# A change to a kernel

A Trainium2 kernel in Tile. Each change is traced through the code before it is run; then its result is given, and at the end why.

## The inputs

From the reference program:

~~~python
D_MODEL = 1024
BATCH = 1
SEQ = 256
DEPTH = 2
GRID_W = 64
CTX_LEN = 256
HEAD_DIM = 64
ROPE_BASE = 10000.0
NORM_EPS = 1e-6
NEG_INF = -1e30
Q_BLOCK = 128
DIFF_HEADS = 4
DIFF_WIDTH = DIFF_HEADS * 2 * HEAD_DIM
NA_HEADS = 8
NA_WIDTH = NA_HEADS * HEAD_DIM
NA_MAX_ROWS = 8
NA_COLS = 16
AB_Q_COLS = DIFF_WIDTH + NA_WIDTH
AB_IN = 3 * DIFF_WIDTH + 3 * NA_WIDTH
AB_OUT = DIFF_WIDTH + NA_WIDTH
GQA_HEADS = 16
GQA_KV_HEADS = 4
GQA_GROUP = GQA_HEADS // GQA_KV_HEADS
SWA_WINDOW = 128
C_Q_COLS = GQA_HEADS * HEAD_DIM
C_KV_COLS = GQA_KV_HEADS * HEAD_DIM
C_IN = C_Q_COLS + 2 * C_KV_COLS
FFN_HIDDEN = (8 * D_MODEL + 3 * 256 - 1) // (3 * 256) * 256
N_EVEN = (DEPTH + 1) // 2
N_ODD = DEPTH // 2
DEPTH_2 = 4
N_MIXERS = 3
MEM_LEN = 256
BLOCK = 128
ROPE_THETA = 10000.0
NEG = -1e30
LN_EPS = 1e-5
RMS_EPS = 1e-6
A_HEADS = 16
A_KV_HEADS = 4
A_HEAD_DIM = 64
A_WINDOW = 128
LRU_WIDTH = D_MODEL
LRU_BLOCKS = 4
LRU_BLOCK_W = LRU_WIDTH // LRU_BLOCKS
LRU_CONV = 4
LRU_C = 8.0
def setup_inputs(seed=0):
    out = dict(first_inputs(seed))
    for name, value in second_inputs(seed + 1).items():
        if name != "x":
            out[name + "_2"] = value
    return out
def setup_inputs(seed=0):
    import zlib
    import numpy as np
    out = dict(_drawn_inputs(seed))
    spreads = {}
    factors = {'norm_g': 8.0,
     'diff_lambda': 8.0,
     'diff_sub_g': 8.0,
     'na_rpb': 8.0,
     'attn_sinks': 8.0,
     'final_g': 5.481,
     'a_sinks_2': 7.629,
     'b_conv_b_2': 8.0,
     'b_b_rgate_2': 38.513,
     'b_b_igate_2': 8.0,
     'c_q_norm_2': 8.0,
     'c_kv_norm_2': 8.0,
     'f_conv_b_2': 8.0}
    for name, (base, spread) in spreads.items():
        noise = np.random.default_rng([zlib.crc32(name.encode()), seed]).standard_normal(out[name].shape)
        drawn = base * np.exp(spread * noise) if base else spread * noise
        out[name] = jnp.asarray(drawn.astype(out[name].dtype))
    for name, factor in factors.items():
        out[name] = (out[name] * factor).astype(out[name].dtype)
    return out
~~~

## The kernel

This version passes the check below. Parts that the changes do not touch are left out, as marked.

~~~python
# ... lines 1 to 4 stand in the diff
import concourse.tile as tile
from concourse import mybir
from concourse._compat import with_exitstack
F32 = mybir.dt.float32
F32R = mybir.dt.float32r
AF = mybir.ActivationFunctionType
ALU = mybir.AluOpType
AX = mybir.AxisListType
PSUM = bass.MemoryType.PSUM
DRAM = bass.MemoryType.DRAM
P = 128
D = 1024
S = 256
KD = D // P
CW = 2048
FF = 2816
NF = FF // P
HD = 64
# ... lines 23 to 32 left out
C_ROPE = 1024
# ... lines 34 to 46 left out
class Net:
    def __init__(self, tc, A, out):
        self.tc = tc
        self.nc = tc.nc
# ... lines 51 to 56 stand in the diff
        for t in range(2):
            ts = slice(t * P, (t + 1) * P)
            for ps, r in zip(banks, raws):
                for f in range(n):
                    for k in range(KD):
                        self.nc.tensor.matmul(ps[:, f * S + t * P : f * S + (t + 1) * P],
                                              r[:, k * n * P + f * P : k * n * P + (f + 1) * P], xv[:, k, ts],
                                              start=k == 0, stop=k == KD - 1)
    def raw(self, src, n=CW):
        r = self.wraw.tile([P, CW], F32, tag="raw", name="raw")
        self.nc.sync.dma_start(r[:, :n], src)
        return r
    def weights(self, src, n=CW):
        nc = self.nc
        r = self.raw(src, n)
        hi = self.whl.tile([P, CW], F32R, tag="whi", name="whi")
        lo = self.whl.tile([P, CW], F32R, tag="wlo", name="wlo")
        h = (n // 2 + 63) // 64 * 64
        for a, b in ((0, h), (h, n)):
            nc.scalar.activation(hi[:, a:b], r[:, a:b], AF.Copy)
            nc.vector.tensor_tensor(lo[:, a:b], r[:, a:b], hi[:, a:b].bitcast(F32), op=ALU.subtract)
        return hi, lo
    def mm3(self, out, l, r, start, stop):
        mm = self.nc.tensor.matmul
        mm(out, l[0], r[0], start=start, stop=False)
        mm(out, l[0], r[1], start=False, stop=False)
        mm(out, l[1], r[0], start=False, stop=stop)
    def copy(self, out, src, scale=None, act=None):
        nc = self.nc
        self.flip ^= 1
        if not act if act is not None else self.flip:
            if scale is None:
                nc.vector.tensor_copy(out, src)
            else:
                nc.vector.tensor_scalar(out, src, scale, None, op0=ALU.mult)
        else:
            nc.scalar.activation(out, src, AF.Copy, scale=1.0 if scale is None else scale)
    def split(self, src, hi, lo, scale=None):
        nc = self.nc
        if scale is None:
            nc.scalar.activation(hi, src, AF.Copy)
            nc.vector.tensor_tensor(lo, src, hi.bitcast(F32), op=ALU.subtract)
        else:
            nc.scalar.activation(hi, src, AF.Identity, scale=scale)
            nc.vector.scalar_tensor_tensor(lo, src, scale, hi.bitcast(F32), ALU.mult, ALU.subtract)
    def transpose(self, out, src):
        k = src.shape[0]
        self.nc.tensor.transpose(out, src, self.ident[:k, :k])
    def pair(self, tag, width):
        hi = self.tp.tile([P, KD, width], F32R, tag=tag + "h", name=tag + "h")
        lo = self.tp.tile([P, KD, width], F32R, tag=tag + "l", name=tag + "l")
        return hi, lo
# ... lines 109 to 114 left out
    def rms_rows(self, src, xn):
        nc = self.nc
        ss = self.sm.tile([P, 1], F32, tag="ss", name="ss")
        nc.scalar.activation(xn, src, AF.Square, accum_out=ss)
        rs = self.rstd(ss, 1.0 / D, RMS_EPS)
        nc.vector.tensor_scalar(xn, src, rs, None, op0=ALU.mult)
    def fm_rows(self, src, t, n, dst, xv, scale, bias):
        nc = self.nc
        ps = self.bank("to"[n])
# ... lines 124 to 127 left out
        else:
            for i in range(4):
                k = 4 * n + i
                p, o = ps[:, i * P : (i + 1) * P], xv[0][:, i, :]
                if i % 2:
                    nc.vector.tensor_scalar(o, p, scale[:, k : k + 1], bias[:, k : k + 1], op0=ALU.mult, op1=ALU.add)
                else:
                    nc.scalar.activation(o, p, AF.Identity, scale=scale[:, k : k + 1], bias=bias[:, k : k + 1])
        hi, lo = (d[:, 4 * n : 4 * n + 4, t * P : (t + 1) * P] for d in dst)
        nc.scalar.activation(hi, xv[0], AF.Copy)
# ... lines 138 to 144 stand in the diff
                    v = self.wk.tile([P, 4, P], F32, tag="w", bufs=4, name="xv")
# ... lines 146 to 151 stand in the diff
        c0 = C_ROPE + kind * 4 * HD + t * 2 * HD
        cos = self.cst[:, c0 : c0 + HD].unsqueeze(1).to_broadcast([P, h, HD])
        sin = self.cst[:, c0 + HD : c0 + 2 * HD]
        w = 16 if kind == 0 else 32
        nb = HD // (2 * w)
        t2 = self.wk.tile([P, 512], F32, tag="w", bufs=4, name="t2")
        s4 = src.rearrange("p (h b u w) -> p h b u w", b=nb, u=2, w=w)
        d4 = t2[:, :width].rearrange("p (h b u w) -> p h b u w", b=nb, u=2, w=w)
# ... lines 160 to 165 left out
                op=ALU.mult,
            )
        nc.vector.tensor_tensor(
# ... lines 169 to 175 stand in the diff
        self.ident = self.cst[:, C_ID : C_ID + P]
        self.fm = self.cp.tile([P, NFM], F32, name="fm")
# ... lines 178 to 183 stand in the diff
        self.nsink = self.cp.tile([P, 48], F32, name="nsink")
        nc.vector.tensor_scalar(self.nsink, sk, -1.0, None, op0=ALU.mult)
        lam = self.wk.tile([P, 4 * HD], F32, tag="v", name="lam")
        nc.sync.dma_start(lam, A["lam"].partition_broadcast(P))
        pr = self.wk.tile([P, 2, HD], F32, tag="v", name="pr")
        lv = lam.rearrange("p (a b d) -> p a b d", a=2, b=2)
        nc.vector.tensor_tensor(pr, lv[:, :, 0, :], lv[:, :, 1, :], op=ALU.mult)
        ls = self.sm.tile([P, 2], F32, tag="ls", name="ls", bufs=1)
        nc.vector.tensor_reduce(ls, pr, axis=AX.X, op=ALU.add)
        nc.scalar.activation(ls, ls, AF.Exp)
        self.lamv = self.cp.tile([P, 1], F32, name="lamv")
        nc.vector.tensor_tensor(self.lamv, ls[:, 0:1], ls[:, 1:2], op=ALU.subtract)
# ... lines 196 to 206 stand in the diff
        nc.scalar.activation(ab, lam2, AF.Abs)
        nc.scalar.activation(e, ab, AF.Exp, scale=-1.0)
        nc.vector.tensor_scalar(s, e, 2.0, None, op0=ALU.add)
# ... lines 210 to 213 left out
        for n in (15, 13, 11, 9, 7, 5, 3, 1):
            nc.vector.tensor_tensor(q, q, s2, op=ALU.mult)
            nc.vector.tensor_scalar(q, q, 1.0 / n, None, op0=ALU.add)
        nc.vector.tensor_tensor(q, q, s, op=ALU.mult)
        nc.vector.tensor_scalar(mx, lam2, -1.0, 0.0, op0=ALU.mult, op1=ALU.max)
# ... lines 219 to 229 stand in the diff
        self.mvd = self.dr.tile([P, 2, D], F32, name="mvd")
        for c in range(4):
            w = [x.rearrange("p (k n) -> p k n", k=KD) for x in self.weights(A["mem_k_w"][c])]
            ps = self.bank("a")
            for f in range(2):
                for k in range(KD):
                    self.mm3(ps[:, f * S : (f + 1) * S], [x[:, k, f * P : (f + 1) * P] for x in w],
                             (mh[:, k, :], ml[:, k, :]), k == 0, k == KD - 1)
# ... lines 238 to 256 stand in the diff
        self.nc.sync.dma_start(self.mk, self.mkd)
# ... lines 258 to 283 stand in the diff
        self.nc.vector.scalar_tensor_tensor(a, scale, 1.0, g, ALU.add, ALU.mult)
        return a
    def row(self, src, tag):
        g = self.gp.tile([P, D], F32, tag=tag, name=tag)
        self.nc.sync.dma_start(g, src.partition_broadcast(P))
        return g
    def pair_attn(self, q, k, nk, v, out, mask=None, bias=None, sink=None):
        nc = self.nc
        e = self.at.tile([P, 2, 512], F32, tag="e", name="e")
        sm = self.sm.tile([P, 2, 4], F32, tag="stat", name="stat")
# ... lines 294 to 322 left out
        for k0 in range(0, nkb, 2):
            kn = min(2, nkb - k0)
            ps = self.bank("t")
            pt = self.at.tile([P, 2, 2, P], F32, tag="pt", name="pt")
# ... lines 327 to 329 left out
                    self.transpose(ps[:, o : o + P], e[:, j, (k0 + i) * P : (k0 + i + 1) * P])
            self.copy(pt[:, :kn], ps[:, : kn * 2 * P].rearrange("p (i j q) -> p i j q", j=2, q=P))
            for i in range(kn):
# ... lines 333 to 345 stand in the diff
            w = chunk(c)
            ps = self.bank("a")
            pc = self.bank("a")
            for t in range(2):
                for k in range(KD):
                    self.mm3(ps[:, t * S : (t + 1) * S], [x[:, k, t * P : (t + 1) * P] for x in xT],
# ... lines 352 to 374 left out
        def rows(dst, c, half):
            w = chunk(c)
            for tt in range(0, 4, 2):
                ps = self.bank("a")
                for j in range(2):
                    t = tt + j
                    for k in range(KD):
                        self.mm3(ps[:, j * S : (j + 1) * S], [x[:, k, t * P : (t + 1) * P] for x in xT],
                                 [x[:, k, :] for x in w], k == 0, k == KD - 1)
# ... lines 384 to 403 stand in the diff
            for hp in range(4):
                bias = None
                if tt < 2:
                    bt = self.wk.tile([P, 2, S], F32, tag="w", bufs=4, name="nab")
                    nc.sync.dma_start(bt, A["na_bias"][hp, tt])
                    bias = lambda j, bt=bt: (0, bt[:, j, :])
                self.pair_attn(
                    lambda j: bq[HD * j : HD * (j + 1), hp, tt * P : (tt + 1) * P],
                    lambda j: bk[HD * j : HD * (j + 1), hp, c0 : c0 + nk],
                    nk,
                    lambda j, kb: bv[:, c0 // P + kb, hp * P + j * HD : hp * P + (j + 1) * HD],
# ... lines 415 to 423 stand in the diff
        nkb = nk // P
        for h in range(4):
            e = self.at.tile([P, 2, 512], F32, tag="e", name="e")
            sm = self.sm.tile([P, 2, 4], F32, tag="stat", name="stat")
            nm, su, rc = (sm[:, :, i] for i in range(3))
            for j in range(2):
                s = self.bank("s")
                hs = slice(HD * j, HD * (j + 1))
                nc.tensor.matmul(s[:, :nk], aq[hs, h, tt * P : (tt + 1) * P], ak[hs, h, c0 : c0 + nk],
# ... lines 433 to 451 left out
        for h in range(4):
            nc.scalar.activation(junk[:, h * P : (h + 1) * P], ops[:, h * P : (h + 1) * P], AF.Square,
                                 accum_out=ss[:, h : h + 1])
        rs = self.rstd(ss, 1.0 / P, RMS_EPS, 4, "rs4")
        on = self.wk.tile([P, 512], F32, tag="w", bufs=4, name="on")
        for h in range(4):
            nc.vector.tensor_scalar(on[:, h * P : (h + 1) * P], ops[:, h * P : (h + 1) * P], rs[:, h : h + 1],
                                    None, op0=ALU.mult)
        ps = self.bank("t")
        for h in range(4):
# ... lines 462 to 484 stand in the diff
        for gi, grp in enumerate(groups):
            hh = self.at.tile([P, 4, 512], F32R, tag="hh", name="hh")
            hl = self.at.tile([P, 4, 512], F32R, tag="hl", name="hl")
            for i, f in enumerate(grp):
                w = [x.rearrange("p (k u n) -> p k u n", k=KD, u=2) for x in self.weights(A["ffn_w13"][0, f])]
                ps = [self.bank("a") for _ in range(2)]
                for u in range(2):
                    for k in range(KD):
                        self.mm3(ps[u], [x[:, k, u, :] for x in w], [x[:, k, :] for x in xT], k == 0, k == KD - 1)
                sg = self.wk.tile([P, 512], F32, tag="w", bufs=4, name="sg")
# ... lines 495 to 500 stand in the diff
                for n in range(2):
                    ns = slice(n * 512, (n + 1) * 512)
                    ps = self.bank("s")
                    for i in range(len(grp)):
                        self.mm3(ps, [x[:, i, tt * P : (tt + 1) * P] for x in (hh, hl)],
                                 [x[:, i % 2, ns] for x in ws[i // 2]], i == 0, i == len(grp) - 1)
                    v = self.wk.tile([P, 512], F32, tag="w", bufs=4, name="v")
                    nc.vector.tensor_tensor(v, ps, gates[tt // 2][:, ns], op=ALU.mult)
                    nc.gpsimd.tensor_tensor(res[tt][:, ns], res[tt][:, ns], v, op=ALU.add)
    def gqa(self, xT, w_qkv, kind, sink, cT=None):
        nc = self.nc
        T = lambda n, shape, b=1: self.at.tile(shape, F32, tag=n, name=n, bufs=b)
        nkt = 4 if cT is not None else 2
        kT, v = T("kT", [P, 2, nkt * P]), T("gv", [P, nkt, S])
        oT = self.pair("T", S)
# ... lines 516 to 518 left out
        for kh in range(2):
            w = [x.rearrange("p (k n) -> p k n", k=4) for x in self.weights(w_qkv[0, kh])]
            for t in range(2):
                for k in range(4):
                    kk = 4 * kh + k
                    self.mm3(kv[t], [x[:, kk, t * P : (t + 1) * P] for x in xT], [x[:, k, :] for x in w],
                             kk == 0, kk == KD - 1)
            if cT is not None:
                for f in range(2):
                    for k in range(4):
                        kk = 4 * kh + k
                        self.mm3(pk[f][:, :S], [x[:, k, f * P : (f + 1) * P] for x in w],
                                 [x[:, kk, :] for x in cT], kk == 0, kk == KD - 1)
                for t in range(2):
                    for k in range(4):
                        kk = 4 * kh + k
# ... lines 535 to 549 left out
        def query(J):
            ps = [self.bank("a") for _ in range(2)]
            for kh in range(2):
                w = [x.rearrange("p (k n) -> p k n", k=4) for x in self.weights(w_qkv[1 + J, kh])]
                for t in range(2):
                    for k in range(4):
                        kk = 4 * kh + k
# ... lines 557 to 567 left out
        def attend(J, qT):
            hs = lambda j: slice(HD * j, HD * (j + 1))
            for t in range(2):
                ops = self.bank("o")
                ts = slice(t * P, (t + 1) * P)
                if cT is not None:
                    for g in range(4):
                        if t == 0:
                            bias = lambda j: (P, self.cst[:, C_MLE0 : C_MLE0 + P])
                        else:
                            bias = lambda j: (0, self.cst[:, C_GE0 : C_GE0 + P])
                        self.pair_attn(
                            lambda j: qT[hs(j), g, ts],
                            lambda j: kT[hs(j), J, :],
                            512,
                            lambda j, kb: v[:, kb, (2 * J + j) * HD : (2 * J + j + 1) * HD],
                            ops[:, g * P : (g + 1) * P],
# ... lines 585 to 590 stand in the diff
                self.split(ops.rearrange("p (g q) -> p g q", g=4), *(o[:, 4 * J : 4 * J + 4, ts] for o in oT))
        q0 = query(0)
        attend(0, q0)
        q1 = query(1)
        attend(1, q1)
        yield oT, [0, 1, 2, 3]
    def quad_attn(self, qT, kT, v, J, t, g, ops, sink):
        nc = self.nc
        nk = (t + 1) * P
        e = self.at.tile([P, 4, S], F32, tag="e", name="e")
        sm = self.sm.tile([P, 4, 4], F32, tag="stat4", name="stat4")
# ... lines 602 to 634 left out
    def project(self, parts, w_o, nch):
        acc = []
        def run(c, w, oT, t, ns=(0, 1)):
            for j in range(2):
                k = 2 * c + j
                for n in ns:
                    self.mm3(acc[t][n], [x[:, k, t * P : (t + 1) * P] for x in oT],
                             [x[:, j, n * 512 : (n + 1) * 512] for x in w], k == 0, k == 2 * nch - 1)
        late = []
        for oT, ready in parts:
            if not acc:
                acc = [[self.bank("a") for _ in range(2)] for _ in range(2)]
            for c in ready:
                w = [x.rearrange("p (k n) -> p k n", k=2) for x in self.weights(w_o[c])]
                if c < nch - 2:
                    for t in range(2):
                        run(c, w, oT, t)
                else:
                    late.append((c, w, oT))
        for t in range(2):
            for n in range(2):
                for c, w, oT in late:
                    run(c, w, oT, t, (n,))
        return acc
    def gated(self, acc, X, gate):
        nc = self.nc
        for t in range(2):
            for n in range(2):
                ns = slice(n * 512, (n + 1) * 512)
                v = self.wk.tile([P, 512], F32, tag="w", bufs=4, name="v")
                nc.vector.tensor_tensor(v, acc[t][n], gate[:, ns], op=ALU.mult)
                nc.vector.tensor_tensor(X[t][:, ns], X[t][:, ns], v, op=ALU.add)
    def layer_norm(self, acc, X, i, dst, xv, last=False):
        nc = self.nc
        g = self.row(self.A["ln_g"][i], "G")
        b = self.row(self.A["ln_b"][i], "B")
# ... lines 671 to 677 stand in the diff
                ns = slice(n * 512, (n + 1) * 512)
                nc.vector.scalar_tensor_tensor(r[:, ns], X[t][:, ns], ALPHA, acc[t][n], ALU.mult, ALU.add)
                nc.vector.bn_stats(st[:, n, :], r[:, ns])
            nc.vector.bn_aggr(mv, st.rearrange("p a b -> p (a b)"))
            rs = self.rstd(mv[:, 1:2], 1.0, LN_EPS)
            for n in range(2):
                ns = slice(n * 512, (n + 1) * 512)
                nc.vector.tensor_scalar(r[:, ns], r[:, ns], mv[:, 0:1], rs, op0=ALU.subtract, op1=ALU.mult)
# ... lines 686 to 692 left out
    def ffn(self, xT, xv, w_up, w_down, conv=None):
        nc = self.nc
        acc = [[self.bank("a") for _ in range(2)] for _ in range(2)]
# ... lines 696 to 699 left out
        def up(f):
# ... lines 701 to 726 left out
            hl = self.at.tile([P, S], F32R, tag="hl", name="hl")
            self.split(hf, hh, hl)
            hid[f] = (hh, hl)
        def down(c, w, t, ns=(0, 1)):
# ... lines 731 to 744 left out
        ws = {c: wd(c) for c in (nd - 2, nd - 1)}
# ... lines 746 to 750 left out
    def cross(self, xT, xv, w_q):
        nc = self.nc
        oT = self.pair("T", S)
# ... lines 754 to 765 left out
        for h in range(4):
# ... lines 767 to 775 left out
            sm = self.sm.tile([P, 2, 4], F32, tag="stat", name="stat")
# ... lines 777 to 799 left out
    def rglru(self, xT, xv):
        nc, A, fm = self.nc, self.A, self.fm
# ... lines 802 to 834 left out
        oT = self.pair("T", S)
        W = lambda n: self.at.tile([P, 2, S], F32, tag=n, name=n, bufs=1 if n == "R" else 2)
        for b in range(4):
            gates = []
# ... lines 839 to 866 left out
    def mla(self, xT):
        nc, A, fm = self.nc, self.A, self.fm
        T = lambda n, shape, dt=F32: self.at.tile(shape, dt, tag=n, name=n, bufs=1)
# ... lines 870 to 872 left out
        def down(src, width):
            ps = [self.bank("a") for _ in range(2)]
            for kh in range(2):
                w = [x[:, : 4 * width].rearrange("p (k n) -> p k n", k=4) for x in self.weights(src[kh], 4 * width)]
                for t in range(2):
                    for k in range(4):
                        kk = 4 * kh + k
# ... lines 880 to 894 left out
        ps = down(A["c_w_dkv"], 320)
# ... lines 896 to 903 left out
        ps = down(A["c_w_dq"], 384)
# ... lines 905 to 927 left out
        oT = self.pair("T", S)
        wk = [x.rearrange("p (k n) -> p k n", k=2) for x in self.weights(A["c_w_k"])]
        scale = 192.0**-0.5
        W = S + P
        for h in range(8):
# ... lines 933 to 945 left out
            cols = (slice(0, P), slice(P, W))
            for t in range(2):
                nk = (t + 1) * P
# ... lines 949 to 952 left out
            sm = self.sm.tile([P, 2, 4], F32, tag="stat", name="stat")
# ... lines 954 to 969 left out
            self.copy(pt, pp[:, :W])
# ... lines 971 to 973 left out
            self.split(po[:, :S], *(o[:, h, :] for o in oT))
            if h % 2:
                yield oT, [h // 2]
@with_exitstack
# ... lines 978 to 1064 stand in the diff
            elif i == 1:
                parts, w_o = net.rglru(xT, xv), A["b_w_o"]
            else:
                parts, w_o = net.mla(xT), A["c_w_o"]
# ... lines 1069 to 1079 stand in the diff
            net.layer_norm(acc, X, 3 * i + 2, xT, xv, last=i == 3)
def _cols(w, kt, n):
    K, N = w.shape
    a = w.reshape(K // (P * kt), kt, P, N // n, n)
    return a.transpose(3, 0, 2, 1, 4).reshape(N // n, K // (P * kt), P, kt * n)
def _rows(w, kt=2):
    K, N = w.shape
    return w.reshape(K // (P * kt), kt, P, N).transpose(0, 2, 1, 3).reshape(K // (P * kt), P, kt * N)
def _fm(v):
    return v.reshape(-1, P).T
def _tables():
# ... lines 1091 to 1103 left out
    ar = (t // 64).astype(f)[:, None] * inv
# ... lines 1105 to 1113 left out
        for tt in range(2):
# ... lines 1115 to 1127 left out
def _na_bias(rpb):
# ... lines 1129 to 1132 left out
    dr = r[None, :] - r[:, None] + 7
# ... lines 1134 to 1137 left out
def _layout(I):
# ... lines 1139 to 1153 left out
    o["lam"] = g("diff_lambda")[0].reshape(-1)
    o["final_g"] = g("final_g")
    o["ln_g"], o["ln_b"] = g("ln_g_2").reshape(12, D), g("ln_b_2").reshape(12, D)
# ... lines 1157 to 1169 stand in the diff
    o["ffn_w13"] = np.stack([_updown(g("ffn_w1")[i], g("ffn_w3")[i]) for i in range(2)])
    o["ffn_w2"] = np.stack([_rows(g("ffn_w2")[i]) for i in range(2)])
    o["a_w_qkv"] = np.stack([_qkv(g("a_w_qkv_2")[i]) for i in range(2)])
    o["a_w_o"] = np.stack([_heads_rows(g("a_w_o_2")[i]) for i in range(2)])
    wb = g("b_w_in_2")[0]
    o["b_w_in"] = _cols(np.concatenate([wb[:, D:], wb[:, :D]], 1), KD, S)[:, 0]
    for n, src in (("b_w_r", "b_w_rgate_2"), ("b_w_i", "b_w_igate_2")):
        o[n] = g(src)[0].reshape(4, 2, P, S).transpose(2, 0, 1, 3).reshape(P, CW)
# ... lines 1178 to 1184 left out
    wk = g("c_w_ukv_2")[0].reshape(S, 8, S)
# ... lines 1186 to 1194 left out
def build(arrays):
    import concourse.bacc as _bacc
    nc = _bacc.Bacc("TRN2", target_bir_lowering=False, num_devices=1)
    A = {
# ... lines 1199 to 1211 left out
~~~

## The check

Each version is built for the chip and then run in the instruction-level simulator with its race detector on. The run must end, and the outputs must be finite and agree with the reference within bounds. A version can fail by a data race, a semaphore race, a deadlock, NaN or inf, wrong values, a read of memory that it has not written, or a refusal by the build. The simulator fills memory that was never written with NaN and refuses most reads of bytes that still belong to an earlier tile. Tile gives a tile its slot at its first write; tiles of one tag take their slots in the order in which the code first writes them, while other ready work may be reordered; a deadlock over slots is found when the kernel is built. The race detector takes semaphore waits and drains, with what follows from them, as order. Queue order serves between TensorE's matmuls and transposes, except in the row-tile case below; on another engine it does not order a compute instruction's write after an earlier compute instruction's read, whatever the distance. It also counts as data races, when nothing orders them, two engines on one PSUM bank and 32-partition quadrant, reads included; two matmuls from different row tiles of one tiling mode into one bank and quadrant; and two Pool instructions in which different Q7 cores both read or both write the same 16 partitions, the cores being counted from each operand's start partition. A wait on an engine's compute instruction covers its earlier compute instructions. Most reads of SBUF or PSUM bytes last written under another tensor's name are refused, padding included.

## Change 1, to the kernel above

~~~diff
--- before.py
+++ after.py
@@ -1,4 +1,5 @@
 import math
+from collections import deque
 from contextlib import ExitStack
 import numpy as np
 import concourse.bass as bass
@@ -51,6 +52,17 @@
         self.A = A
         self.out = out
         self.flip = 0
+        self.work = deque()
+        self.mods = {}
+    def fill(self, n=1):
+        while n and self.work:
+            if next(self.work[0], None) is None:
+                self.work.popleft()
+            else:
+                n -= 1
+    def drain(self):
+        while self.work:
+            self.fill()
     def bank(self, tag):
         return self.psum.tile([P, 512], F32, tag=tag, name="bank" + tag, bufs=self.banks[tag])
     def fp32_groups(self, banks, raws, xv, n):
@@ -138,7 +150,7 @@
         nc.vector.tensor_tensor(lo, xv[0], hi.bitcast(F32), op=ALU.subtract)
     def modulated(self, src, dst, col, a, b, xv=None):
         for t in range(2):
-            xn = self.wk.tile([P, D], F32, tag="r", name="xn")
+            xn = self.rp.tile([P, D], F32, tag="r", name="xn")
             self.rms_rows(src[t], xn)
             for n in range(2):
                 if xv is None:
@@ -146,6 +158,22 @@
                 else:
                     v = xv[:, 4 * n : 4 * n + 4, t * P : (t + 1) * P]
                 self.fm_rows(xn[:, n * 512 : (n + 1) * 512], col // P + t, n, dst, [v], a, b)
+    def normed_rows(self, src, xv):
+        for t, x in enumerate(src):
+            xn = self.rp.tile([P, D], F32, tag="r", name="xn")
+            self.rms_rows(x, xn)
+            for n in range(2):
+                ps = self.bank("to"[n])
+                for i in range(4):
+                    self.transpose(ps[:, i * P : (i + 1) * P], xn[:, n * 512 + i * P : n * 512 + (i + 1) * P])
+                self.copy(xv[:, 4 * n : 4 * n + 4, t * P : (t + 1) * P], ps.rearrange("p (k q) -> p k q", k=4))
+    def scaled(self, xv, dst, cols, a, b):
+        nc = self.nc
+        for k in range(KD):
+            x = xv[:, k, cols]
+            nc.vector.tensor_scalar(x, x, a[:, k : k + 1], b[:, k : k + 1], op0=ALU.mult, op1=ALU.add)
+            nc.scalar.activation(dst[0][:, k, cols], x, AF.Copy)
+            nc.vector.tensor_tensor(dst[1][:, k, cols], x, dst[0][:, k, cols].bitcast(F32), op=ALU.subtract)
     def rope(self, dst, src, width, kind, t):
         nc = self.nc
         h = width // HD
@@ -169,7 +197,14 @@
             dst.rearrange("p (h d) -> p h d", d=HD), src.rearrange("p (h d) -> p h d", d=HD), cos, op=ALU.mult
         )
         nc.gpsimd.tensor_tensor(dst, dst, t2[:, :width], op=ALU.add)
-    def constants(self):
+    def condition(self):
+        nc = self.nc
+        self.cs = self.pa.tile([P, KD, 32], F32, name="cs")
+        nc.vector.memset(self.cs, 0.0)
+        craw = self.sm.tile([P, KD, 2], F32, tag="craw", name="craw", bufs=1)
+        nc.sync.dma_start(craw, self.A["cs"])
+        nc.scalar.activation(self.cs[:, :, 0:2], craw, AF.Silu)
+    def tables(self):
         nc, A = self.nc, self.A
         self.cst = self.cp.tile([P, NCONST], F32, name="cst")
         nc.sync.dma_start(self.cst, A["consts"])
@@ -178,6 +213,8 @@
         nc.sync.dma_start(self.fm, A["fm"])
         self.neghalf = self.cp.tile([P, 8], F32, name="neghalf")
         nc.vector.memset(self.neghalf, -0.5)
+    def constants(self):
+        nc, A = self.nc, self.A
         sk = self.cp.tile([P, 48], F32, name="sk")
         nc.sync.dma_start(sk, A["sinks"].partition_broadcast(P))
         self.sink = sk
@@ -196,11 +233,6 @@
         nc.vector.tensor_scalar(self.lamv, self.lamv, LAM_INIT, None, op0=ALU.add)
         self.subg = self.cp.tile([P, 1], F32, name="subg")
         nc.vector.tensor_scalar(self.subg, self.fm[:, FM_SUBG : FM_SUBG + 1], 1.0 - LAM_INIT, None, op0=ALU.mult)
-        self.cs = self.pa.tile([P, KD, 32], F32, name="cs")
-        nc.vector.memset(self.cs, 0.0)
-        craw = self.sm.tile([P, KD, 2], F32, tag="craw", name="craw", bufs=1)
-        nc.sync.dma_start(craw, A["cs"])
-        nc.scalar.activation(self.cs[:, :, 0:2], craw, AF.Silu)
         lam2 = self.fm[:, FM_LAM : FM_LAM + 8]
         t = lambda n: self.sm.tile([P, 8], F32, tag="sp" + n, name="sp" + n, bufs=1)
         ab, e, s, s2, q, mx = t("a"), t("e"), t("s"), t("s2"), t("q"), t("m")
@@ -219,11 +251,10 @@
         self.lru_z = self.cp.tile([P, 8], F32, name="lru_z")
         nc.vector.scalar_tensor_tensor(self.lru_z, q, 2.0, mx, ALU.mult, ALU.add)
         nc.vector.tensor_scalar(self.lru_z, self.lru_z, -0.5 * LRU_C, None, op0=ALU.mult)
-    def memory(self):
+    def memory(self, pool):
         nc, A = self.nc, self.A
         mraw = self.raw(A["memT"])
-        mh = self.whl.tile([P, CW], F32R, tag="whi", name="memh")
-        ml = self.whl.tile([P, CW], F32R, tag="wlo", name="meml")
+        mh, ml = (pool.tile([P, CW], F32R, name=n) for n in ("memh", "meml"))
         self.split(mraw, mh, ml)
         mh, ml = (m.rearrange("p (k t) -> p k t", k=KD) for m in (mh, ml))
         self.mkd = self.dr.tile([P, KD, S], F32, name="mkd")
@@ -238,19 +269,18 @@
             o = self.wk.tile([P, 512], F32, tag="w", bufs=4, name="mko")
             self.copy(o, ps)
             nc.sync.dma_start(self.mkd[:, 2 * c : 2 * c + 2, :], o.rearrange("p (f t) -> p f t", f=2))
-        for n in range(2):
-            pst = [self.bank("a") for _ in range(2)]
-            for kh in range(2):
-                w = [x.rearrange("p (k n) -> p k n", k=4) for x in self.weights(A["mem_v_w"][n, kh])]
-                for t in range(2):
-                    for k in range(4):
-                        kk = kh * 4 + k
-                        self.mm3(pst[t], [m[:, kk, t * P : (t + 1) * P] for m in (mh, ml)],
-                                 [x[:, k, :] for x in w], kk == 0, kk == KD - 1)
+            yield True
+        for c in range(4):
+            w = [x.rearrange("p (k n) -> p k n", k=KD) for x in self.weights(A["mem_v_w"][c])]
+            ps = self.bank("a")
             for t in range(2):
-                o = self.wk.tile([P, 512], F32, tag="w", bufs=4, name="mvo")
-                self.copy(o, pst[t])
-                nc.sync.dma_start(self.mvd[:, t, n * 512 : (n + 1) * 512], o)
+                for k in range(KD):
+                    self.mm3(ps[:, t * S : (t + 1) * S], [m[:, k, t * P : (t + 1) * P] for m in (mh, ml)],
+                             [x[:, k, :] for x in w], k == 0, k == KD - 1)
+            o = self.wk.tile([P, 512], F32, tag="w", bufs=4, name="mvo")
+            self.copy(o, ps)
+            nc.sync.dma_start(self.mvd[:, :, c * S : (c + 1) * S], o.rearrange("p (t n) -> p t n", t=2))
+            yield True
     def load_memory(self, pool):
         self.mk = pool.tile([P, KD, S], F32, name="mk")
         self.mv = pool.tile([P, 2, D], F32, name="mv")
@@ -258,26 +288,34 @@
         self.nc.sync.dma_start(self.mv, self.mvd)
     def ada(self, l, p):
         nc, A = self.nc, self.A
-        ps = self.bank("m")
+        ps = self.bank(self.adabank)
         for k in range(KD):
-            r = self.raw(A["ada_w"][l, p, k])
+            r = self.araw.tile([P, CW], F32, tag="adaw", name="adaw")
+            nc.sync.dma_start(r, A["ada_w"][l, p, k])
             for q in range(4):
                 nc.tensor.matmul(ps[32 * q : 32 * q + 32, :], self.cs[:, k, :], r[:, q * 512 : (q + 1) * 512],
                                  start=k == 0, stop=k == KD - 1, skip_group_check=True)
+            if k < KD - 1:
+                yield True
         ev = self.wk.tile([P, 512], F32, tag="w", bufs=4, name="adaev")
         bi = self.wk.tile([P, 512], F32, tag="w", bufs=4, name="adab")
         nc.sync.dma_start(bi, A["ada_b"][l, p])
         nc.vector.tensor_tensor(ev, ps, bi, op=ALU.add)
-        md = self.dr.tile([2, 2048], F32, name=f"md{l}{p}")
-        for q in range(4):
-            nc.sync.dma_start(md[:, q * 512 : (q + 1) * 512], ev[32 * q : 32 * q + 2, :])
-        rows = self.wk.tile([32, P], F32, tag="v", name="modrows")
-        nc.sync.dma_start(rows, md.rearrange("s (j c) -> (s j) c", c=P))
-        ps2 = self.bank("t")
-        self.transpose(ps2[:, :32], rows)
+        ps = self.bank("t")
+        for c in range(4):
+            self.transpose(ps[:, c * P : (c + 1) * P], ev[:, c * P : (c + 1) * P])
         mf = (self.cp if l else self.pa).tile([P, 2, 2, KD], F32, name=f"mf{l}{p}")
-        nc.vector.tensor_copy(mf, ps2[:, :32].rearrange("p (s v k) -> p s v k", s=2, v=2))
-        return md, mf
+        for s in range(2):
+            nc.vector.tensor_copy(mf[:, s, :, :].rearrange("p v k -> p (v k)").rearrange("p (q c) -> p c q", c=4),
+                                  ps.rearrange("p (c q r) -> p c q r", c=4, q=4)[:, :, :, s])
+        md = None
+        if p:
+            md = self.dr.tile([2, D], F32, name=f"md{l}{p}")
+            for q in range(2):
+                o = 32 * (2 * (p - 1) + q)
+                nc.sync.dma_start(md[:, q * 512 : (q + 1) * 512], ev[o : o + 2, :])
+        self.mods[l, p] = md, mf
+        yield True
     def gain(self, l, j, scale):
         a = self.cp.tile([P, KD], F32, tag=f"gain{l}{j}", name="gain", bufs=2)
         g = self.fm[:, FM_NORM + (2 * l + j) * KD : FM_NORM + (2 * l + j + 1) * KD]
@@ -333,13 +371,10 @@
                 for j in range(2):
                     nc.tensor.matmul(out[HD * j : HD * (j + 1), :], v(j, k0 + i), pt[:, i, j, :],
                                      start=k0 + i == 0, stop=k0 + i == nkb - 1, skip_group_check=True)
-    def mixer_ab(self, xT):
+    def mixer_ab(self, xT, ap, inner, oA, later):
         nc, A = self.nc, self.A
-        T = lambda n, shape: self.at.tile(shape, F32, tag=n, name=n, bufs=1)
-        aq, ak = T("aq", [P, 4, 512]), T("ak", [P, 4, 512])
-        bq, bk = T("bq", [P, 4, 512]), T("bk", [P, 4, 512])
-        av, bv = T("av", [P, 4, 512]), T("bv", [P, 4, 512])
-        xh, xl = xT
+        aq, ak, av = (ap.tile([P, 4, 512], F32, name=n) for n in ("aq", "ak", "av"))
+        bq, bk, bv = (self.at.tile([P, 4, 512], F32, name=n, bufs=1) for n in ("bq", "bk", "bv"))
         def chunk(c):
             return [x.rearrange("p (k n) -> p k n", k=KD) for x in self.weights(A["w_in_ab"][c])]
         def roped(dst, c, half, scale):
@@ -384,20 +419,27 @@
                 self.copy(dst[:, tt : tt + 2, half * S : (half + 1) * S], ps.rearrange("p (j n) -> p j n", j=2))
         for half in range(2):
             roped(ak, 4 + half, half, None)
+            self.fill(1)
         for half in range(2):
             roped(aq, half, half, 0.125)
+            self.fill(1)
         for half in range(2):
             rows(av, 6 + half, half)
-        oT = self.pair("T", 2 * S)
+            self.fill(1)
         for tt in range(4):
             c0, nk = (0, 512) if tt < 2 else (S, S)
-            self.diff_attn(tt, c0, nk, aq, ak, av, oT)
+            self.diff_attn(tt, c0, nk, aq, ak, av, oA)
         for half in range(2):
             plain(bk, 8 + half, half, None)
+            self.fill(1)
         for half in range(2):
             plain(bq, 2 + half, half, 0.125)
+            self.fill(2)
         for half in range(2):
             rows(bv, 10 + half, half)
+            self.fill(2)
+        inner.close()
+        oB = later()
         for tt in range(4):
             c0, nk = (0, 512) if tt < 2 else (S, S)
             ops = self.bank("o")
@@ -415,9 +457,8 @@
                     ops[:, hp * P : (hp + 1) * P],
                     bias=bias,
                 )
-            self.split(ops.rearrange("p (h t) -> p h t", h=4),
-                       *(o[:, 4:8, tt * P : (tt + 1) * P] for o in oT))
-        return oT
+                self.fill(1)
+            self.split(ops.rearrange("p (h t) -> p h t", h=4), *(o[:, :, tt * P : (tt + 1) * P] for o in oB))
     def diff_attn(self, tt, c0, nk, aq, ak, av, oT):
         nc = self.nc
         ops = self.bank("o")
@@ -462,23 +503,21 @@
             self.transpose(ps[:, h * P : (h + 1) * P], on[:, h * P : (h + 1) * P])
         self.split(ps.rearrange("p (h t) -> p h t", h=4), *(o[:, 0:4, tt * P : (tt + 1) * P] for o in oT),
                    scale=self.subg)
-    def out_ab(self, oT, res, gates):
-        nc, A = self.nc, self.A
-        for c in range(4):
-            w = [x.rearrange("p (k n) -> p k n", k=KD) for x in self.weights(A["w_out_ab"][c])]
-            for t2 in range(0, 4, 2):
+    def out_ab(self, oT, half, res, gates):
+        nc = self.nc
+        ws = [[x.rearrange("p (k n) -> p k n", k=2) for x in self.weights(self.A["w_out_ab"][2 * half + c])]
+              for c in range(2)]
+        for tt in range(4):
+            for n in range(2):
+                ns = slice(n * 512, (n + 1) * 512)
                 ps = self.bank("a")
-                for j in range(2):
-                    tt = t2 + j
-                    for k in range(KD):
-                        self.mm3(ps[:, j * S : (j + 1) * S], [x[:, k, tt * P : (tt + 1) * P] for x in oT],
-                                 [x[:, k, :] for x in w], k == 0, k == KD - 1)
-                for j in range(2):
-                    tt = t2 + j
-                    v = self.wk.tile([P, S], F32, tag="v", name="v")
-                    cs = slice(c * S, (c + 1) * S)
-                    nc.vector.tensor_tensor(v, ps[:, j * S : (j + 1) * S], gates[tt // 2][:, cs], op=ALU.mult)
-                    nc.gpsimd.tensor_tensor(res[tt][:, cs], res[tt][:, cs], v, op=ALU.add)
+                for k in range(4):
+                    self.mm3(ps, [x[:, k, tt * P : (tt + 1) * P] for x in oT], [x[:, k % 2, ns] for x in ws[k // 2]],
+                             k == 0, k == 3)
+                v = self.wk.tile([P, 512], F32, tag="w", bufs=4, name="v")
+                nc.vector.tensor_tensor(v, ps, gates[tt // 2][:, ns], op=ALU.mult)
+                nc.gpsimd.tensor_tensor(res[tt][:, ns], res[tt][:, ns], v, op=ALU.add)
+                yield True
     def swiglu4(self, xT, res, gates):
         nc, A = self.nc, self.A
         groups = [list(range(a, min(a + 4, NF))) for a in range(0, NF, 4)]
@@ -495,6 +534,7 @@
                 nc.scalar.activation(sg, ps[0], AF.Silu)
                 nc.vector.tensor_tensor(sg, sg, ps[1], op=ALU.mult)
                 self.split(sg, hh[:, i, :], hl[:, i, :])
+                self.fill(1 if f < 20 else 2)
             ws = [[x.rearrange("p (k n) -> p k n", k=2) for x in self.weights(A["ffn_w2"][0, grp[0] // 2 + c])]
                   for c in range(len(grp) // 2)]
             for tt in range(4):
@@ -585,6 +625,7 @@
                             bias=bias,
                             sink=sink + 8 * J + 2 * g,
                         )
+                        self.fill(1 if g % 2 else 0)
                 else:
                     for g in range(0, 4, 2):
                         self.quad_attn(qT, kT, v, J, t, g, ops, sink + 8 * J + 2 * g)
@@ -671,7 +712,7 @@
         gf = self.fm[:, FM_LNG + i * KD : FM_LNG + (i + 1) * KD]
         bf = self.fm[:, FM_LNB + i * KD : FM_LNB + (i + 1) * KD]
         for t in range(2):
-            r = self.wk.tile([P, D], F32, tag="r", name="r")
+            r = self.rp.tile([P, D], F32, tag="r", name="r")
             st = self.sm.tile([P, 2, 6], F32, tag="st", name="st")
             mv = self.sm.tile([P, 2], F32, tag="mv", name="mv")
             for n in range(2):
@@ -978,87 +1019,117 @@
 def tile_kernel(ctx: ExitStack, tc: tile.TileContext, A: dict, out: bass.AP):
     nc = tc.nc
     net = Net(tc, A, out)
-    pool = lambda name, bufs=1, **k: ctx.enter_context(tc.tile_pool(name=name, bufs=bufs, **k))
-    net.cp = pool("cp")
-    net.sm = pool("sm", 4)
-    net.dr = pool("dr", space=DRAM)
-    net.wk = pool("wk", 2)
-    net.gp = pool("gp", 1)
+    def sub(st, name, bufs=1, **k):
+        return st.enter_context(tc.tile_pool(name=name, bufs=bufs, reuse_waits="tile", **k))
+    net.cp = sub(ctx, "cp")
+    net.sm = sub(ctx, "sm", 4)
+    net.dr = ctx.enter_context(tc.tile_pool(name="dr", bufs=1, space=DRAM))
+    net.wk = sub(ctx, "wk", 2)
     xs = net.cp.tile([P, 2, D], F32, name="xs")
     X = [xs[:, t, :] for t in range(2)]
-    vec = lambda m, s, v: m[1][:, s, v, :]
-    def scope(name, raw, hl, ada=False):
+    def scope(name, raw, hl, ada=0):
         st = ExitStack()
-        net.wraw = st.enter_context(tc.tile_pool(name=name + "r", bufs=raw))
-        net.whl = st.enter_context(tc.tile_pool(name=name + "s", bufs=hl))
-        net.psum = st.enter_context(tc.tile_pool(name=name + "p", bufs=1, space=PSUM))
+        net.wraw = sub(st, name + "r", raw)
+        net.whl = sub(st, name + "s", hl)
+        net.psum = sub(st, name + "p", space=PSUM)
         net.banks = dict(a=2, s=2, t=2, o=1, m=1) if ada else dict(a=4, s=2, t=1, o=1)
+        net.adabank = "m" if ada else "o"
         return st
-    with tc.tile_pool(name="pa", bufs=1) as net.pa, tc.tile_pool(name="tA", bufs=1) as net.tp:
-        net.constants()
-        with scope("wA", 3, 2, True):
-            with tc.tile_pool(name="cx0", bufs=1) as cxp:
+    m = net.mods
+    with ExitStack() as right:
+        net.pa = sub(right, "pa", side="right")
+        with scope("wA", 3, 2, True) as st:
+            net.araw = sub(st, "ar")
+            inner = ExitStack()
+            xT = [sub(inner, "xT" + n, side="right").tile([P, KD, 2 * S], F32R, name="xT" + n) for n in "hl"]
+            with ExitStack() as cst:
+                cxp = sub(cst, "cx0")
+                net.rp = sub(cst, "rp0", 2)
                 cx = cxp.tile([P, 2, D], F32, name="cx")
+                xv = cxp.tile([P, KD, 2 * S], F32, name="xv")
                 C = [cx[:, t, :] for t in range(2)]
+                net.condition()
                 for t in range(2):
                     nc.sync.dma_start(X[t], A["x"][t * P : (t + 1) * P, :])
+                net.tables()
+                for t in range(2):
                     nc.sync.dma_start(C[t], A["ctx"][t * P : (t + 1) * P, :])
-                net.memory()
-                m00 = net.ada(0, 0)
+                net.work.append(net.ada(0, 0))
+                net.fill(4)
+                net.normed_rows(X + C, xv)
+                net.drain()
+                for s in range(2):
+                    mf = m[0, 0][1]
+                    net.scaled(xv, xT, slice(s * S, (s + 1) * S), net.gain(0, 0, mf[:, s, 1, :]), mf[:, s, 0, :])
+                net.constants()
+            net.work.extend((net.ada(0, 1), net.ada(0, 2)))
+            net.at = sub(st, "atA", 2)
+            def later():
+                net.drain()
+                cx = sub(right, "cxA", side="right").tile([P, 2, D], F32, name="cx")
+                C[:] = [cx[:, t, :] for t in range(2)]
+                for t in range(2):
+                    nc.sync.dma_start(C[t], A["ctx"][t * P : (t + 1) * P, :])
+                net.gp = sub(right, "gpA", side="right")
+                gate = [net.row(m[0, 1][0][s], "GB"[s]) for s in range(2)]
+                oB = [sub(cst, "oB" + n, side="right").tile([P, 4, 2 * S], F32R, name="oB" + n) for n in "hl"]
+                net.work.append(net.out_ab(oA, 0, X + C, gate))
+                net.work.append(net.out_ab(oB, 1, X + C, gate))
+                return oB
+            cst = ExitStack()
+            oA = [net.at.tile([P, 4, 512], F32R, name="oA" + n, bufs=1) for n in "hl"]
+            net.mixer_ab(xT, sub(inner, "ap", side="right"), inner, oA, later)
+            net.drain()
+            cst.close()
+        net.rp = sub(ctx, "rp", 2)
+        with ExitStack() as both:
+            net.tp = sub(both, "tA")
+            with scope("wB", 3, 3) as st:
+                net.araw = sub(st, "ar")
+                net.at = sub(st, "atB", 2)
                 xT = net.pair("T", 2 * S)
                 for s, src in enumerate((X, C)):
-                    net.modulated(src, xT, s * S, net.gain(0, 0, vec(m00, s, 1)), vec(m00, s, 0))
-            with tc.tile_pool(name="atA", bufs=2) as net.at:
-                oT = net.mixer_ab(xT)
-                m01 = net.ada(0, 1)
-                m02 = net.ada(0, 2)
-                m10 = net.ada(1, 0)
-                m11 = net.ada(1, 1)
-                m12 = net.ada(1, 2)
-        cst = ExitStack()
-        cx = cst.enter_context(tc.tile_pool(name="cx1", bufs=1)).tile([P, 2, D], F32, name="cx")
-        C = [cx[:, t, :] for t in range(2)]
-        for t in range(2):
-            nc.sync.dma_start(C[t], A["ctx"][t * P : (t + 1) * P, :])
-        with cst:
-            with scope("wB", 3, 3), tc.tile_pool(name="atB", bufs=2) as net.at:
-                gate = [net.row(m01[0][s, 0:D], "GB"[s]) for s in range(2)]
-                net.out_ab(oT, X + C, gate)
+                    net.modulated(src, xT, s * S, net.gain(0, 1, m[0, 2][1][:, s, 0, :]), m[0, 1][1][:, s, 1, :])
+                gate = [net.row(m[0, 2][0][s], "GB"[s]) for s in range(2)]
+                net.work.extend(net.ada(1, p) for p in range(3))
+                net.swiglu4(xT, X + C, gate)
+                net.drain()
                 xT = net.pair("T", 2 * S)
                 for s, src in enumerate((X, C)):
-                    net.modulated(src, xT, s * S, net.gain(0, 1, vec(m02, s, 0)), vec(m01, s, 1))
-                gate = [net.row(m02[0][s, D : 2 * D], "GB"[s]) for s in range(2)]
-                net.swiglu4(xT, X + C, gate)
-                both = net.pair("T", 2 * S)
-                for s, src in enumerate((X, C)):
-                    net.modulated(src, both, s * S, net.gain(1, 0, vec(m10, s, 1)), vec(m10, s, 0))
-        xT, cT = ([x[:, :, s * S : (s + 1) * S] for x in both] for s in range(2))
-        with scope("wC", 3, 3), tc.tile_pool(name="atC", bufs=3) as net.at, tc.tile_pool(name="tB", bufs=1) as net.tp:
-            gate = net.row(m11[0][0, 0:D], "G")
-            acc = net.project(net.gqa(xT, A["w_in_c"], 0, 0, cT), A["w_out_c"], 4)
-            net.gated(acc, X, gate)
+                    net.modulated(src, xT, s * S, net.gain(1, 0, m[1, 0][1][:, s, 1, :]), m[1, 0][1][:, s, 0, :])
+            right.close()
+            net.gp = sub(ctx, "gp", side="right")
+            xT, cT = ([x[:, :, s * S : (s + 1) * S] for x in xT] for s in range(2))
+            with scope("wC", 3, 2) as st:
+                net.at = sub(st, "atC", 2)
+                net.tp = sub(st, "tB")
+                gate = net.row(m[1, 1][0][0], "G")
+                net.work.append(net.memory(sub(st, "mem")))
+                acc = net.project(net.gqa(xT, A["w_in_c"], 0, 0, cT), A["w_out_c"], 4)
+                net.drain()
+                net.gated(acc, X, gate)
     ctx.enter_context(scope("wD", 3, 3))
-    net.load_memory(pool("mem"))
-    net.tp = pool("tC", 2)
-    xvp = pool("xv", 1)
+    net.load_memory(sub(ctx, "mkv"))
+    net.tp = sub(ctx, "tC", 2)
+    xvp = sub(ctx, "xv")
     newv = lambda: xvp.tile([P, KD, S], F32, tag="xv", name="xv")
     xT, xv = net.pair("T", S), newv()
-    net.modulated(X, xT, 0, net.gain(1, 1, vec(m12, 0, 0)), vec(m11, 0, 1), xv)
-    with tc.tile_pool(name="atD", bufs=2) as net.at:
-        gate = net.row(m12[0][0, D : 2 * D], "G")
+    net.modulated(X, xT, 0, net.gain(1, 1, m[1, 2][1][:, 0, 0, :]), m[1, 1][1][:, 0, 1, :], xv)
+    with tc.tile_pool(name="atD", bufs=2, reuse_waits="tile") as net.at:
+        gate = net.row(m[1, 2][0][0], "G")
         acc = net.ffn(xT, xv, A["ffn_w13"][1], A["ffn_w2"][1])
         net.gated(acc, X, gate)
         fg = net.row(A["final_g"], "B")
         xT, xv = net.pair("T", S), newv()
         for t in range(2):
-            xn = net.wk.tile([P, D], F32, tag="r", name="xn")
+            xn = net.rp.tile([P, D], F32, tag="r", name="xn")
             net.rms_rows(X[t], xn)
             for n in range(2):
                 ns = slice(n * 512, (n + 1) * 512)
                 nc.vector.tensor_tensor(X[t][:, ns], xn[:, ns], fg[:, ns], op=ALU.mult)
                 net.fm_rows(X[t][:, ns], t, n, xT, [xv[:, 4 * n : 4 * n + 4, t * P : (t + 1) * P]], None, None)
     for i in range(4):
-        with tc.tile_pool(name=f"atM{i}", bufs=2) as net.at:
+        with tc.tile_pool(name=f"atM{i}", bufs=2, reuse_waits="tile") as net.at:
             if i % 3 == 0:
                 j = i // 3
                 parts, w_o = net.gqa(xT, A["a_w_qkv"][j], 1, 16 * (1 + j)), A["a_w_o"][j]
@@ -1069,11 +1140,11 @@
             acc = net.project(parts, w_o, 4)
             xT, xv = net.pair("T", S), newv()
             net.layer_norm(acc, X, 3 * i, xT, xv)
-        with tc.tile_pool(name=f"atX{i}", bufs=2) as net.at:
+        with tc.tile_pool(name=f"atX{i}", bufs=2, reuse_waits="tile") as net.at:
             acc = net.project(net.cross(xT, xv, A["x_w_q"][i]), A["x_w_o"][i], 4)
             xT, xv = net.pair("T", S), newv()
             net.layer_norm(acc, X, 3 * i + 1, xT, xv)
-        with tc.tile_pool(name=f"atF{i}", bufs=2) as net.at:
+        with tc.tile_pool(name=f"atF{i}", bufs=2, reuse_waits="tile") as net.at:
             acc = net.ffn(xT, xv, A["f_w_up"][i], A["f_w_down"][i], conv=i)
             if i < 3:
                 xT, xv = net.pair("T", S), newv()
@@ -1157,13 +1228,13 @@
     o["memT"] = _rows(g("mem_2")[0].T, KD)[0]
     wkv = g("mem_w_kv_2")
     o["mem_k_w"] = _cols(wkv[:, :D], KD, S)[:, 0]
-    o["mem_v_w"] = _cols(wkv[:, D:], 4, 512)
+    o["mem_v_w"] = _cols(wkv[:, D:], KD, S)[:, 0]
     o["ada_w"] = g("ada_w").reshape(2, KD, P, 3, CW).transpose(0, 3, 1, 2, 4)
     ab = np.zeros((2, 3, 4, 32, 512), np.float32)
     ab[:, :, :, 0:2, :] = g("ada_b").reshape(2, 3, 4, 1, 512)
     o["ada_b"] = ab.reshape(2, 3, P, 512)
     o["w_in_ab"] = _cols(g("w_in_ab")[0], KD, S)[:, 0]
-    o["w_out_ab"] = _cols(g("w_out_ab")[0], KD, S)[:, 0]
+    o["w_out_ab"] = _rows(g("w_out_ab")[0])
     o["na_bias"] = _na_bias(g("na_rpb")[0])
     o["w_in_c"] = _qkv(g("w_in_c")[0])
     o["w_out_c"] = _heads_rows(g("w_out_c")[0])
~~~

### Trace

1. Hunks in order.
- Net gains `work`, `mods`, `fill`, `drain`: a queue of generators stepped from inside other phases.
- Tag "r" moves from `wk` to `rp`; `normed_rows` and `scaled` are added (banks t/o, buffer `xv`).
- `constants` is split into `condition`, `tables`, `constants`.
- `memory` becomes a generator with eight yields; `mem_v_w` now comes in four column chunks.
- `ada` becomes a generator: own `araw` pool, bank `adabank`, four transposes in place of the DRAM round trip, `md` cut to [2, D].
- `mixer_ab` takes pools, uses `oA`/`oB`, calls `fill`, closes `inner`, calls `later`.
- `out_ab` becomes a generator over half the contraction, with `w_out_ab` laid out by rows.
- `swiglu4` and `gqa` get `fill` calls; `tile_kernel` uses left and right pool stacks.

2. `ada` values. `ps[:, c*P:(c+1)*P]` holds the transpose of `ev[:, c*P:(c+1)*P]`, so column c·128+32q+r is row 32q+r, that is mod vector element q·512+c·128+p for s=r. The destination view indexes q·4+c of (v k), which is element (4q+c)·128+p. The two agree. All 128 rows of `ev` are written, because `cs` is 32 wide and memset to zero before its two live columns. `md` for p=1 takes rows 0 and 32 (elements 0 to 1023), for p=2 rows 64 and 96 (1024 to 2047); these match the old `m01[0][s, 0:D]` and `m02[0][s, D:2D]`.

3. `ada` banks. In wA it holds "m", which no other printed line uses. The banks total 2+2+2+1+1 = 8. In wB it holds "o" over eight steps while `swiglu4` asks only for "a" and "s" in the printed lines; `fm_rows`, which takes "o", runs before the work is queued and after `net.drain()`. Steps there: 20·1 + (f=20 and 21)·2 = 24, which is 3·8. The four quadrant writes into one bank are column tiles with K=128, not different row tiles.

4. Could `memory` deadlock in wC against `project`, which holds all four "a" banks until `gated`? `memory` yields 4+4 = 8 times. The `fill(1 if g % 2 else 0)` calls are 2 (J)·2 (t)·2 (g=1,3) = 8, all before the `yield oT` of `gqa` that lets `project` allocate `acc`. The later drain only meets the end of the generator. The count is exact, so the cycle does not form. With whl at 2, `late` holds exactly two weight pairs, which fits.

5. `mem_v_w`: `_cols(.., KD, S)[:, 0]` is [4, P, 2048], viewed as (k n) with n=256. Each t writes 256 columns of one bank, one group after the other; `mvd[:, :, c*S:(c+1)*S]` takes (t n). The values keep their places.

6. Pool order. Right side: `pa`, xTh, xTl, ap; `inner.close()` frees ap, xTl, xTh; then cxA, gpA, oBh, oBl; `cst.close()` frees the oB pools, and `right.close()` the rest. Last in, first out holds. `later` refers to the second `cst`, assigned before the call. `rp0` closes before wA ends, and nothing printed in `mixer_ab` asks for tag "r". The SBUF total cannot be formed, since NCONST and many lines are left out.

7. Weight slots during B attention. `out_ab` holds two pairs in whl (2 buffers) across yields. The printed B loop calls no `weights`, and the second `out_ab` starts only after the first is exhausted. No slot is waited on by its own holder.

8. Is `oB` always written before `out_ab(oB, ...)` reads it? `later` first drains, then queues `net.out_ab(oA, 0, X + C, gate)` and `net.out_ab(oB, 1, X + C, gate)`. Each generator runs `for tt in range(4)`, `for n in range(2)` and yields after each pair: eight steps. In `fill`, an exhausted generator is popped without decrementing n, so every `fill(1)` performs a real step while any remain.

The B loop has `for tt in range(4)`, `for hp in range(4)`, with `self.fill(1)` inside the hp loop: 16 calls. The write `self.split(ops..., *(o[:, :, tt * P : (tt + 1) * P] for o in oB))` follows the hp loop.

- Attention tt=0,1: fills 1 to 8 run all of the oA generator. `oA` was completed by the four `diff_attn` calls.
- tt=2: fill 9 pops oA and runs oB step (0,0); fills 10 to 12 run (0,1), (1,0), (1,1). Columns 0 to 255 were split after tt=0 and tt=1. Good.
- tt=3, hp=0,1: fills 13, 14 run (2,0), (2,1), columns 256 to 383, split after tt=2. Good.
- tt=3, hp=2: fill 15 runs (3,0): `x[:, k, 3*P:4*P] for x in oT`, columns 384 to 511 of oBh and oBl. Their only write is the split after hp=3.
- tt=3, hp=3: fill 16 runs (3,1) on the same columns.

9. Can any line write those columns earlier, or defer the step? `oB` is made fresh in `later`, with one write per tt. The fill count is not conditional, and the queue holds exactly 16 steps. Tile derives dependencies from the order in which code is traced, so the matmul in step (3,0) gets no dependency on the later split; the split instead becomes a write after that read. The final `net.drain()` finds nothing left to do. The columns therefore hold never-written bytes, or bytes of the earlier xT/ap tiles from the right-side space.

10. Remaining places. `w_out_ab` by rows gives [4, P, 2048]; the halves take chunks 0,1 and 2,3, matching A heads in rows 0 to 511 and B heads in 512 to 1023. `scaled` works in place on `xv` after `normed_rows` has written every column. Both hold.

11. Ranking: the read of oB columns 384 to 511 before their split is certain on every schedule, since the traced order itself places the read first. No other fault was found. Forecast: the run is stopped at that TensorE read of unwritten or foreign bytes.

Verdict before the run: it reads memory that it has not written, or goes out of bounds (chance of passing: 4 in 100).

### Result

The version read memory that it had not written, or went out of bounds.

~~~text
RuntimeError: Attempt to read data for sbuf tensor oBh_2139 (id: 200) accessed memory that's potentially conflicting with
  - xTl_89 (line 1044, id: 8)
~~~

## Trying a fix

Steps 8 and 9 found this fault. `oBh_2139` is the high half of `oB`, read by the fifteenth `self.fill(1)`; `xTl_89`, line 1044, is the earlier `xTl` tile, closed with `inner`, whose bytes the unsplit columns 384 to 511 still carry.

~~~diff
--- before.py
+++ after.py
@@ -458,5 +458,5 @@
                     bias=bias,
                 )
-                self.fill(1)
+                self.fill(1 if tt < 3 or hp < 2 else 0)
             self.split(ops.rearrange("p (h t) -> p h t", h=4), *(o[:, :, tt * P : (tt + 1) * P] for o in oB))
     def diff_attn(self, tt, c0, nk, aq, ak, av, oT):
~~~

Fourteen fills remain, ending with `oB` step (2,1). The two steps of tt=3 now run in `net.drain()`, traced after the last split and before `cst.close()`, so Tile orders the matmuls behind it. No tile or pool is added. The remaining risk is a second fault in later phases that the stopped run hid, such as the counts in wB and wC, which recount correctly. Chance of passing: 85 in 100.

The patched version passed the check.

The passing run confirms that the read of unsplit columns was the fault and that no second one lay behind it in this check; the patched version was not run on a chip. "the fifteenth `self.fill(1)`" holds only within the attention loop, since eight such calls precede it. The patch cures the fault: only the two steps that could not run there move to `net.drain()`. Its literal condition must follow any change of the step counts.

## Why change 1 failed

The rule that decides the case is the checker's: most reads of bytes that still belong to an earlier tile are refused, a matmul's among them. Before change 1, `net.out_ab(oT, X + C, gate)` was called after `mixer_ab` had traced every split.

A chip would be harmed (not run): the traced order makes the split follow the read, so the matmul would take stale data.

The trace in hindsight. Step 8 decided it, and its count of fills against yields holds. Step 9 left open whether the bytes were unwritten or came from `xT`/`ap`; the message settled that. Step 6 left the SBUF total unformed; the failing version got past the build, so space did not stop it. Steps 6 and 7 rest on printed lines only, since parts of `mixer_ab`, `diff_attn` and `pair_attn` are left out. The patched version keeps the pool order and the `memory` and `ada` steps that the trace cleared.

To carry over. When a generator that reads a tile is stepped from inside the loop that fills that tile, number the steps against the writes to the last trip. In Tile a read traced before its write gets no dependency on that write, and a late write only becomes ordered after the read.
